# A change to a kernel

A Trainium2 kernel in raw Bass. Each change is traced through the code before it is run; then its result is given, and at the end why.

## The inputs

From the reference program:

~~~python
D_MODEL = 1024
BATCH = 1
SEQ = 512
DEPTH = 1
HEAD_DIM = 128
HEADS_PER_GROUP = 4
DILATION_GROUPS = ((128, 1), (512, 4), (2048, 16))
N_GROUPS = 3
ATT_WIDTH = HEADS_PER_GROUP * HEAD_DIM
QKV_WIDTH = N_GROUPS * ATT_WIDTH
BAND_BLOCK = 128
LRU_WIDTH = D_MODEL
LRU_BLOCKS = 16
LRU_BLOCK_DIM = LRU_WIDTH // LRU_BLOCKS
CONV_WIDTH = 4
LRU_C = 8.0
N_BRANCHES = 2
NORM_EPS = 1e-6
NEG_INF = -1e30
SPLIT_SIZES = (QKV_WIDTH, QKV_WIDTH, QKV_WIDTH, ATT_WIDTH, LRU_WIDTH, LRU_WIDTH, N_BRANCHES * D_MODEL)
IN_WIDTH = 3 * QKV_WIDTH + ATT_WIDTH + 2 * LRU_WIDTH + N_BRANCHES * D_MODEL
DEPTH_2 = 2
HEAD_DIM_2 = 64
GM_GROUPS = 4
GM_CHUNK = 128
GM_WIDTH = GM_GROUPS * HEAD_DIM_2
DA_HEADS = 4
DA_QK_DIM = HEAD_DIM_2 // 2
DA_V_DIM = HEAD_DIM_2
DA_QK_WIDTH = DA_HEADS * 2 * DA_QK_DIM
DA_WIDTH = DA_HEADS * DA_V_DIM
NSA_HEADS = 8
NSA_KV_GROUPS = 2
NSA_WIDTH = NSA_HEADS * HEAD_DIM_2
NSA_KV_WIDTH = NSA_KV_GROUPS * HEAD_DIM_2
CMP_LEN = 32
CMP_STRIDE = 16
SLC_LEN = 64
def setup_inputs(seed=0):
    out = dict(first_inputs(seed))
    for name, value in second_inputs(seed + 1).items():
        if name != "x":
            out[name + "_2"] = value
    return out
def setup_inputs(seed=0):
    import zlib
    import numpy as np
    out = dict(_drawn_inputs(seed))
    spreads = {}
    factors = {'b_mod': 4.075,
     'g_pre': 3.17,
     'conv_b': 6.705,
     'b_rg': 64.0,
     'b_ig': 52.069,
     'g_post': 3.913,
     'gm_ln_g_2': 8.0,
     'gm_b_s_2': 2.962,
     'da_lambda_2': 8.0,
     'da_sub_g_2': 6.299,
     'nsa_cmp_pe_2': 48.731}
    for name, (base, spread) in spreads.items():
        noise = np.random.default_rng([zlib.crc32(name.encode()), seed]).standard_normal(out[name].shape)
        drawn = base * np.exp(spread * noise) if base else spread * noise
        out[name] = __import__('jax').numpy.asarray(drawn.astype(out[name].dtype))
    for name, factor in factors.items():
        out[name] = (out[name] * factor).astype(out[name].dtype)
    return out
~~~

## The kernel

This version passes the check below. Parts that the changes do not touch are left out, as marked.

~~~python
import math
import numpy as np
import concourse.bass as bass
from concourse import mybir
F32 = mybir.dt.float32
F32R = mybir.dt.float32r
ALU = mybir.AluOpType
ACT = mybir.ActivationFunctionType
AX = mybir.AxisListType.X
NEG = -1.0e30
BIG = 3.0e38
EPS = 1e-6
# ... lines 13 to 69 left out
    def up(self, key, by=1):
        self.n += by
        self.new[key] = self.n
        return self.sem, by
# ... lines 74 to 77 left out
class Eng(Sig):
# ... lines 79 to 81 left out
    def up(self, key, lets=None):
        if lets is not None:
            self.let[lets] = (self.name, key)
        return super().up(key)
    def wait_ge(self, sig, key):
        v = sig.value(key)
        if v > self.seen.get(sig.name, 0):
            self.e.wait_ge(sig.sem, v)
            self.seen[sig.name] = v
class Banks:
    def __init__(self, tiles, old):
        self.t, self.turn, self.held, self.at, self.let = tiles, {}, [None] * 8, {}, old.get("let", {})
# ... lines 94 to 97 left out
        before, self.held[i], self.at[key] = self.held[i], key, i
# ... lines 99 to 107 left out
    def add(name, w, c0, n, k0=0, nk=NK, kind="split"):
# ... lines 109 to 206 left out
NSA_ITEMS = [(c, b, br) for c in range(4) for b in (3, 0, 2, 1) for br in range(2)]
ALL = (0, 1, 2, 3, 4, 5, 6, 7)
B_DENSE, B_AUX = (0, 1, 2, 3), (4, 5, 6, 7)
# ... lines 210 to 216 left out
def build(nc, A, out, old):
    new = {}
    pe, act, dve, pool, sp = (Eng(nc, e, n, old, new) for e, n in (
# ... lines 220 to 222 left out
    def sig(name):
        return Sig(nc, name, old, new)
    sb_at = [(nc.sbuf_base + 63) // 64 * 64]
    def sb(name, cols, dt=F32, at=None):
        off = sb_at[0] if at is None else at
        t = nc.alloc_sbuf_tensor_at(name, [128, cols], dt, offset=off)
        if at is None:
            sb_at[0] += cols * 4
        assert off + cols * 4 <= nc.sbuf_usable_end, (name, off)
        return t
    ps = Banks([nc.alloc_psum_tensor(f"bank{i}", [128, 512], F32) for i in range(8)], old)
    x = sb("x", NK * S)[:, :].rearrange("p (c s) -> p c s", c=NK)
    at_h = sb_at[0]
    h_hi, h_lo = (sb(n, NK * S, F32R)[:, :].rearrange("p (c s) -> p c s", c=NK) for n in ("h_hi", "h_lo"))
    at_a = sb_at[0]
# ... lines 238 to 242 left out
    for n in RES:
        cst[n] = res[:, o:o + RESW.get(n, 128)]
        o += RESW.get(n, 128)
# ... lines 246 to 251 stand in the diff
    csil = small[:, 0:16]
    mod = [small[:, 16:40], small[:, 40:112], small[:, 112:184]]
    amul = small[:, 184:240]
    mu, hg, gp = amul[:, 16:24], amul[:, 24:32], amul[:, 8:16]
# ... lines 256 to 263 stand in the diff
    xs = [sb(f"xs{i}", 1024, at=at_h + 8192 + 4096 * i) for i in range(4)]
    vs = [sb("vs0", 128, at=at_h + 24576)] + [tmp[4][:, 128 * i:128 * i + 128] for i in (3, 0, 1, 2)]
    sqs = [sb(f"sqs{i}", 1024, at=at_h + 4096 * i) for i in range(2)]
    xn = [sb(f"xn{c}", 512, at=at_h + 16384 + 2048 * c) for c in range(NK)]
    msum = [sb(f"msum{q}", 512, at=phase0 + 32768 + 2048 * q) for q in range(2)] * 2
    cb = [sb(f"cb{k}", 128, at=phase0 + 32768 + 4096 + 512 * k) for k in range(NK)]
    mw = [sb(f"mw{q}", 4096, at=(at_a + 16384 * q) if q < 2 else (phase0 + 16384 * (q - 2)))[:, :].rearrange(
        "p (k n) -> p k n", k=NK) for q in range(4)]
    outin = sb("outin", NK * S, at=phase0)[:, :].rearrange("p (c s) -> p c s", c=NK)
    phase1 = phase0 + NK * S * 4
    here = carve(phase1)
    upad = [here(f"upad{i}", 516) for i in range(2)]
    uc, lsg = ([here(f"{n}{i}", 512) for i in range(4)] for n in ("uc", "sg"))
    la, ii = ([here(f"{n}{i}", 512) for i in range(2)] for n in ("la", "ii"))
    la += [sb(f"la{i}", 512, at=at_a + 2048 * (4 + i)) for i in (2, 3)]
    ii += [sb(f"ii{i}", 512, at=at_a + 16384 + 2048 * (4 + i)) for i in (2, 3)]
    wrg, wig = here("wrg", 1024), here("wig", 1024)
    here = carve(phase1)
    gm, q_a, k_a = here("gm", 1280), here("q_a", 1536), here("k_a", 1536)
    vf = sb("vf", 512, at=phase1 + 2048)
    qk2 = [[q_a, k_a], [sb("q_b", 1536, at=at_a + 8192), sb("k_b", 1536, at=at_a + 24576)]]
    vg = here("vv", 3 * 4 * 256)[:, :].rearrange("p (g t n) -> p g t n", g=3, t=4)
    Es = [here(f"E1_{i}", 512) for i in range(8)]
    ast, amx, atx = [here(f"ast{i}", 64) for i in range(2)], here("amx", 64), here("atx", 64)
    mg = [sb(f"mg{i}", 512, at=phase1 + 5120 + 2048 * i) for i in range(6)]
    rs2 = mg[0]
    here = carve(phase0)
    l2t = here("l2t", 1024 + 64)
    NC_, NS_, CC, CS = l2t[:, 0:512], l2t[:, 512:1024], l2t[:, 1024:1056], l2t[:, 1056:1088]
    pcT = sb("pcT", 1024, at=phase0)
    gmb, wsT = here("gmb", 256), here("wsT", 512)
# ... lines 295 to 305 stand in the diff
    lamt = here("lamt", 200)
# ... lines 307 to 312 stand in the diff
    xa = sb("xa", 1024, at=at_a)
    gmu = sb("gmu", 1024, at=at_a + 16384)
    gx = sb("gx", 1024, at=at_a + 16384)
    dat = sb("dat", 1024, at=at_a + 4096)
    dq = sb("dq", 1024, at=at_a + 16384 + 4096)
    dk = sb("dk", 1024, at=at_a + 8192)
    DE = E5 + [sb(f"E2_{7 + i}", 512, at=at_a + 16384 + 8192 + 2048 * i) for i in range(2)] + exs[1:]
    swaps = [sb(f"swap{i}", 512, at=at_a + 16384 * i + 12288) for i in range(2)]
    groups = vector_rows(A)
    vcol, col, vspan = {}, 0, []
    for g in groups:
# ... lines 324 to 327 left out
        vspan.append((first, col))
# ... lines 329 to 334 left out
    index = {n: i for i, n in enumerate(names)}
    split = [i for i, n in enumerate(names) if units[n][3] != "raw"]
    extra = {index[n] for n in names if n[0] == "dq" or n[0] == "g" and n[2] == 0 and n[1] != ("f", 0, 0)}
    place_of, prior, holder = {index["wo", 2]: 3, index["wo", 3]: 4}, {}, [None] * 5
    w_his += [sb("w_hi3", 2048, F32R, at=phase1 + 17408), sb("w_hi4", 2048, F32R, at=at_a + 8192)]
    w_los += [sb("w_lo3", 2048, F32R, at=phase1 + 25600), sb("w_lo4", 2048, F32R, at=at_a + 24576)]
    for n_, i in enumerate(i for i in split if i not in extra and i not in place_of):
# ... lines 342 to 368 left out
    def sp_raw(limit):
        while upto["sp"] <= min(limit, len(names) - 1):
            i = upto["sp"]
            parts, nk, n, kind = units[names[i]]
            if i >= 2:
                if i - 2 in place_of:
                    sp.wait_ge(w_lo, (i - 2, halves(i - 2) - 1))
                else:
                    sp.wait_ge(pe, unit_end[names[i - 2], 0])
            for part, o0, w, *at_k in parts:
                k0, k1 = (at_k[0], at_k[0] + part[4]) if at_k else (0, nk)
                nc.sync.dma_start(view(raw[i % 2], nk, n)[:, k0:k1, o0:o0 + w], wview(*part)).then_inc(
# ... lines 381 to 390 left out
    def act_w(name, ahead=1, last=1):
        for i, h in due("act", name, ahead, last):
# ... lines 393 to 397 left out
            if i in extra and names[i][0] == "g" and names[i][1][2]:
                act.wait_ge(pe, ("ns", names[i][1][1], 31, 1))
# ... lines 400 to 404 left out
            nc.scalar.activation(o, r, ACT.Copy).then_inc(*w_hi.up((i, h)))
    def dve_w(name, ahead=1, last=1):
        for i, h in due("dve", name, ahead, last):
            dve.wait_ge(w_hi, (i, h))
            o, r = half(w_los[place_of[i]], i, h)
            nc.vector.tensor_tensor(o, r, half(w_his[place_of[i]], i, h)[0].bitcast(F32), ALU.subtract).then_inc(
# ... lines 411 to 494 left out
    def acc_key(st, i):
        j, k0, nk = pieces[st][i]
        return "acc", st, j, k0 + nk - 1
    def sp_ada(st, i):
        j, k0, nk = pieces[st][i]
        w, c0, _ = plan[st][j]
        _, t, landed = ada_slot(st, i)
        same = [m for m in range(i) if ada_slot(st, m)[1] is t]
        if same:
            sp.wait_ge(dve, acc_key(st, same[-1]))
        elif st == ("f", 1, 0):
            sp.wait_ge(dve, acc_key(("f", 0, 1), i - 4))
        nc.sync.dma_start(view(t, nk, 512), wview(w, c0, 512, k0, nk)).then_inc(*landed.up((st, i), 16))
    def dve_ada(st, i):
        j, k0, nk = pieces[st][i]
# ... lines 510 to 553 left out
    COLS = (H0, H1, FULL)
# ... lines 555 to 577 left out
    def act_rstd(st, hv, key, lets, rstd=rstd):
        cols = COLS[hv]
        act.wait_ge(pe, key)
        ln_exp()
        nc.scalar.activation(rstd[:, cols], ps.of(lets)[:, cols], ACT.Ln, scale=1.0 / D, bias=eps_c).then_inc(
            *act.up(("ln", st, hv), lets=lets))
        act.wait_ge(act, PREV)
        nc.scalar.activation(rstd[:, cols], rstd[:, cols], ACT.Exp, scale=-0.5).then_inc(*act.up(("rstd", st, hv)))
    def act_modulate(st, hv, add, h_free, between=None):
        cols = COLS[hv]
        for c in range(NK):
# ... lines 589 to 592 left out
            nc.scalar.activation(h_hi[:, c, cols], y, ACT.Identity, bias=add[:, c:c + 1]).then_inc(*act.up(("hh", st, hv, c)))
            for f in (between or {}).get(c, ()):
                f()
    def dve_modulate(st, hv, mul, add, between=None, rstd=rstd):
        cols = COLS[hv]
        def low(c):
            dve.wait_ge(act, ("hh", st, hv, c))
            nc.vector.scalar_tensor_tensor(h_lo[:, c, cols], tmp[c % 4][:, cols], add[:, c:c + 1],
                                           h_hi[:, c, cols].bitcast(F32), ALU.add, ALU.subtract).then_inc(
# ... lines 602 to 616 left out
    def act_split(key, c, src, by):
        act.wait_ge(dve, by)
        nc.scalar.activation(a_hi[:, c, :], src, ACT.Copy).then_inc(*act.up(("ah",) + key))
    def dve_split(key, c, src):
        dve.wait_ge(act, ("ah",) + key)
        nc.vector.tensor_tensor(a_lo[:, c, :], src, a_hi[:, c, :].bitcast(F32), ALU.subtract).then_inc(*dve.up(("a",) + key))
# ... lines 623 to 676 left out
    def sp_start():
# ... lines 678 to 689 left out
        sp.wait_ge(pool, "wg0")
# ... lines 691 to 783 left out
    def act_chunk(q):
        for c in (2 * q, 2 * q + 1):
# ... lines 786 to 792 left out
            nc.scalar.activation(h_hi[:, c, :], tmp[c % 4][:, :], ACT.Copy).then_inc(*act.up(("hh", "b1", c)))
# ... lines 794 to 852 left out
        at = 424 + 4 * (q % 2)
# ... lines 854 to 864 left out
    def dve_low(q):
        for c in (2 * q, 2 * q + 1):
            dve.wait_ge(act, ("hh", "b1", c))
            nc.vector.tensor_tensor(h_lo[:, c, :], tmp[c % 4][:, :], h_hi[:, c, :].bitcast(F32), ALU.subtract).then_inc(
# ... lines 869 to 903 left out
        elif func in (ACT.Silu, ACT.Sigmoid, ACT.Tanh, ACT.Sqrt, ACT.Gelu_apprx_tanh):
            tables[0] = None
        return func
    def pe_gates_of(c):
        br, bi = bank(("br", c), B_AUX), bank(("bi", c), B_AUX)
        pe.wait_ge(ld_wg, 0)
        pe.wait_ge(dve, ("conv", c))
        nc.tensor.matmul(br[:, :], wrg[:, c * 128:c * 128 + 128], uc[c % 4][:, :], start=True, stop=True).then_inc(
# ... lines 912 to 914 left out
    def act_u(c):
        act.wait_ge(pe, ("U", c))
        act.wait_ge(dve, ("conv", c - 2) if c >= 2 else ("pad", c))
        nc.scalar.activation(upad[c % 2][:, 3:515], ps.of(("U", c))[:, :], ACT.Copy).then_inc(
            *act.up(("u", c), lets=("U", c)))
    def act_gates_of(p):
# ... lines 921 to 927 left out
        for c in (2 * p, 2 * p + 1):
            act.wait_ge(pe, ("br", c))
            if c >= 4:
                act.wait_ge(dve, ("scan", c - 4))
            nc.scalar.activation(la[c % 4][:, :], ps.of(("br", c))[:, :], use(ACT.Tanh), scale=0.5,
                                 bias=half_b[:, c:c + 1]).then_inc(*act.up(("r", c), lets=("br", c)))
# ... lines 934 to 1028 left out
        for ks in ((4, 5), (6, 7)):
# ... lines 1030 to 1062 left out
    def sp_b_ada(s):
        for n, when in enumerate(B_WHEN):
            if when == s + 1:
                if n == 0:
                    sp.wait_ge(dve, ("a", "b", 7))
                if n == 8:
                    sp.wait_ge(pe, ended(("pb", 3)))
# ... lines 1070 to 1240 left out
    def copy_part(e, j, n):
# ... lines 1242 to 1246 left out
        if e is act:
            nc.scalar.activation(o, src, ACT.Copy).then_inc(*act.up(("ap", j, n), lets=("at", j, n)))
        else:
            nc.vector.tensor_copy(o, src).then_inc(*dve.up(("ap", j, n), lets=("at", j, n)))
    def dve_att(j):
# ... lines 1252 to 1274 left out
        def gathered():
# ... lines 1276 to 1288 left out
            nc.vector.tensor_tensor(W.rearrange("p (o e) -> p o e", o=2), mn.unsqueeze(1).to_broadcast((128, 2, 8)),
                                    N.rearrange("p (o e) -> p o e", o=2), ALU.subtract).then_inc(*dve.up(("aw", j)))
# ... lines 1291 to 1319 left out
    def act_att(j):
# ... lines 1321 to 1336 left out
        for i in range(4):
            E = att_E(j, i)[:, 0 if i else 128:256]
            nc.scalar.activation(E, E, ACT.Copy, scale=st[:, 56 + i:57 + i]).then_inc(*act.up(("an", j, i)))
# ... lines 1340 to 1375 left out
    def value_flat(e, key):
        o, src = vf[:, :].rearrange("p (r q) -> p q r", r=4), ps.of(key)[:, :].rearrange("p (q r) -> p q r", r=4)
        e.wait_ge(pe, key)
        if e is act:
            nc.scalar.activation(o, src, ACT.Copy).then_inc(*act.up(("vf",) + key[1:], lets=key))
        else:
            nc.vector.tensor_copy(o, src).then_inc(*dve.up(("vf",) + key[1:], lets=key))
    def value_rows(e, key):
# ... lines 1384 to 1387 left out
        if e is act:
            nc.scalar.activation(o, src, ACT.Copy).then_inc(*act.up(key, lets=t))
# ... lines 1390 to 1420 left out
    def act_attention():
        att = None
        for s, name, j, done in att_sequence():
# ... lines 1424 to 1426 left out
            for m in range(4 if name[0] == "pa" else 2):
# ... lines 1428 to 1432 left out
                if name[0] == "qk" and m == 0:
# ... lines 1434 to 1439 left out
                    nc.scalar.activation(att_q(qk2[jh % 2][0][:, g * 512:g * 512 + 512], g), att_from(ps.of(key)[:, :], g),
                                         ACT.Copy).then_inc(*act.up(("q", jh, g), lets=key))
# ... lines 1442 to 1444 left out
                elif name[0] == "v" and m == 1:
                    act.wait_ge(pe, key)
                    nc.scalar.activation(vg[:, name[2], 2:4, :], ps.of(key)[:, :].rearrange("p (t n) -> p t n", t=2),
                                         ACT.Copy).then_inc(*act.up(name + (1,), lets=key))
# ... lines 1449 to 1468 left out
    def dve_attention():
        att = None
        for s, name, j, done in att_sequence():
# ... lines 1472 to 1474 left out
            for m in range(4 if name[0] == "pa" else 2):
# ... lines 1476 to 1484 left out
                if name[0] == "qk" and m == 1:
# ... lines 1486 to 1489 left out
                    kd, src = qk2[jh % 2][1][:, g * 512:g * 512 + 512], ps.of(key)[:, :]
                    if g:
                        kd, src = att_q(kd, g), att_from(src, g)
                    nc.vector.tensor_copy(kd, src).then_inc(*dve.up(("k", jh, g), lets=key))
# ... lines 1494 to 1519 left out
    def sp_attention():
        sp.wait_ge(dve, acc_key("b", 6))
# ... lines 1522 to 1525 left out
    def pe_out():
        us = {}
        for hv in range(2):
            for q in range(4):
                if hv == 0:
                    us[q] = unit(("wo", q))
                if (hv, q) == (0, 0):
                    dense(("wo", q), [(("wo", c, hv), bank(("wo", c, hv), W_DENSE)) for c in range(2)], us[q], 0, H, NK,
                          lambda k: pe.wait_ge(dve, ("h", "wo", 0, k)), cols=COLS[hv])
# ... lines 1535 to 1542 left out
    def act_wo(c, hv):
        cols = COLS[hv]
# ... lines 1545 to 1548 left out
        nc.scalar.activation(outin[:, c, cols], ps.of(("wo", c, hv))[:, cols], ACT.Copy, scale=gp[:, c:c + 1]).then_inc(
# ... lines 1550 to 1552 left out
        nc.scalar.activation(o[:, cols], ps.of(("wo", c, hv))[:, cols], ACT.Square).then_inc(
            *act.up(("sq", "b2", c, hv), lets=("wo", c, hv)))
    def act_out():
        for c in range(NK):
# ... lines 1557 to 1559 left out
            nc.scalar.activation(h_hi[:, c, :], outin[:, c, :], ACT.Copy).then_inc(*act.up(("hh", "wo", 0, c)))
# ... lines 1561 to 1579 left out
    def dve_wo_split(c):
        dve.wait_ge(act, ("hh", "wo", 0, c))
        nc.vector.tensor_tensor(h_lo[:, c, :], outin[:, c, :], h_hi[:, c, :].bitcast(F32), ALU.subtract).then_inc(
            *dve.up(("h", "wo", 0, c)))
    def dve_x(hv, between):
        cols = COLS[hv]
        def add(c):
            dve.wait_ge(dve, ("on", hv, c))
            nc.vector.tensor_tensor(x[:, c, cols], x[:, c, cols], outin[:, c, cols], ALU.add).then_inc(
                *dve.up(("xo", hv, c)))
        dve.wait_ge(act, ("rstd", "b2", hv))
        for c in range(NK):
            dve.wait_ge(act, ("z", c, hv))
            nc.vector.tensor_tensor(outin[:, c, cols], outin[:, c, cols], rstd[:, cols], ALU.mult).then_inc(
# ... lines 1594 to 1620 left out
    def pe_first(st, units_, ring):
        us = [(name, unit(name), [(key, bank(key, ring)) for key in keys]) for name, keys in units_]
        for hv in range(2):
            for name, u, fills in us:
# ... lines 1625 to 1633 left out
                dense(name, fills if hv else [(None, t) for _, t in fills], u, 0, H, NK,
                      lambda k: pe.wait_ge(dve, ("h", st, hv, k)), cols=COLS[hv], hook=hook)
# ... lines 1636 to 1712 left out
        add = md[:, 48 * i:48 * i + 8]
# ... lines 1714 to 1753 left out
    def dve_ffn(st):
# ... lines 1755 to 1757 left out
        add = md[:, k * 8:k * 8 + 8]
# ... lines 1759 to 1762 left out
        for n, name in ffn_units(st):
# ... lines 1764 to 1779 left out
            elif name[0] == "d":
# ... lines 1781 to 1783 left out
                elif (g, q) != (2, 3):
# ... lines 1785 to 1792 left out
    def sp_ffn(st):
        b4 = before(st)
        for n, name in ffn_units(st):
            sp_raw(index[name] + 2)
            for j in ([0, 1] if n == 0 else [n + 1]):
                if j < len(pieces[st]):
                    if j == 0:
                        if b4 is None:
                            sp.wait_ge(pe, ("wo", 7, 1))
                        elif b4[0] == "m":
                            sp.wait_ge(pe, ended(("o2", b4[1], 1)))
                    sp_ada(st, j)
    ld_da, ld_l2, ld_lam, ld_w2 = sig("da_in"), sig("l2_in"), sig("lam_in"), sig("w2_in")
# ... lines 1806 to 1811 stand in the diff
        return tmp[p % 2 * 2], tmp[p % 2 * 2 + 1]
    def rope_where(l, p):
        if p < 4:
            t = dat[:, 0:512], dat[:, 512:1024]
        else:
            t = NC_, NS_
        every = slice(0, 128)
        if p < 2:
# ... lines 1820 to 1830 stand in the diff
            act.wait_ge(dve, ("rd", l, p - 2))
        nc.scalar.activation(pair(p)[0][:, :], ps.of(key)[:, :], ACT.Copy).then_inc(*act.up(("rq", l, p), lets=key))
    def sp_rope(l, p):
        n = 16 if p < 4 else 32
        sp.wait_ge(act, ("rq", l, p))
        for r in range(0, 128, n):
            o = r ^ n
            nc.sync.dma_start(swaps[p % 2][r:r + n, :], pair(p)[0][o:o + n, :]).then_inc(*swap_in[p % 2].up((l, p), 16))
    def dve_rope(l, p):
        (cos, sin), dsts = rope_where(l, p)
        q0, q1 = pair(p)
        dve.wait_ge(ld_da if p < 4 else ld_l2, l)
        dve.wait_ge(act, ("rq", l, p))
        nc.vector.tensor_tensor(q1[:, :], q0[:, :], cos, ALU.mult).then_inc(*dve.up(("rc", l, p)))
        q0 = swaps[p % 2]
# ... lines 1846 to 1854 stand in the diff
    def pe_da(l):
        od = [None]
        def step(s):
            if s < 16:
                c, b, par = DA_ITEMS[s]
                w = (b + 1) * 128
                for m in range(2):
                    t = bank(("ds", l, s, m), M_SC)
                    pe.wait_ge(dve, ("rd", l, 3))
                    r = slice((par * 2 + m) * 32, (par * 2 + m) * 32 + 32)
# ... lines 1865 to 1867 left out
            if 0 <= n < 16 and n % 2 == 0:
# ... lines 1869 to 1880 left out
                m.then_inc(*pe.up(("dav", l, n + 1)))
# ... lines 1882 to 1900 left out
    def act_da_copy(l, n):
# ... lines 1902 to 1905 left out
        if n >= 4:
            act.wait_ge(pe, ("dav", l, (n - 4) // 2 * 2 + 1))
        nc.scalar.activation(da_P[n % 4][:, 0:w], ps.of(("dt", l, n))[:, 0:w], ACT.Copy).then_inc(
# ... lines 1909 to 1954 left out
    def act_da(l):
        def first_map(n):
# ... lines 1957 to 1960 left out
            nc.scalar.activation(E0, E0, ACT.Copy, scale=sts[n][:, 2:3]).then_inc(*act.up(("dk", l, n)))
        for s in range(22):
# ... lines 1963 to 1977 left out
            if s in (11, 19):
                c = s // 19
                o = dat[:, c * 512:c * 512 + 512]
                act.wait_ge(pe, ("dav", l, 8 * c + 7))
                nc.scalar.activation(o, ps.of(("od", l, c))[:, :], ACT.Copy).then_inc(*act.up(("do", l, c), lets=("od", l, c)))
# ... lines 1983 to 2030 left out
    def act_hidden(l, m):
        t = ps.of(("hb", l, m))
        act.wait_ge(pe, ("hb", l, m))
        nc.scalar.activation(hsum[0:64, :], t[64:128, 0:256], ACT.Copy).then_inc(*act.up(("h1", l, m)))
# ... lines 2035 to 2039 left out
        nc.scalar.activation(z, z, use(ACT.Ln), bias=ones[0:64, 0:1]).then_inc(*act.up(("h4", l, m)))
        act.wait_ge(act, PREV)
        nc.scalar.activation(z, z, use(ACT.Exp), scale=-1.0).then_inc(*act.up(("hs", l, m)))
# ... lines 2043 to 2056 left out
    def act_hidden_turn(l, m):
        act.wait_ge(pe, ("ht", l, m))
        nc.scalar.activation(hid[m][:, :], ps.of(("ht", l, m))[:, 0:128], ACT.Copy).then_inc(
# ... lines 2060 to 2069 left out
    def act_kc(l):
        act.wait_ge(pe, ("hk", l))
        nc.scalar.activation(lamt[:, 0:64], ps.of(("hk", l))[:, 0:64], ACT.Copy).then_inc(*act.up(("ka", l), lets=("hk", l)))
    def pe_kc_turn(l):
        t = bank(("kr", l), M_ROPE)
        pe.wait_ge(act, ("ka", l))
        nc.tensor.matmul(t[:, 0:64], cst["R64"], lamt[:, 0:64], start=True, stop=True).then_inc(*pe.up(("kr", l)))
    def dve_kc(l):
        def g2(a):
            return a.rearrange("p (g c) -> p g c", g=2)
        ka, kb, kc = lamt[:, 0:64], lamt[:, 64:128], lamt[:, 128:192]
        cb, sb2 = (t.unsqueeze(1).to_broadcast((128, 2, 32)) for t in (CC, CS))
        dve.wait_ge(ld_l2, l)
        dve.wait_ge(act, ("ka", l))
        nc.vector.tensor_tensor(g2(kb), g2(ka), cb, ALU.mult).then_inc(*dve.up(("kb", l)))
        dve.wait_ge(pe, ("kr", l))
# ... lines 2086 to 2096 stand in the diff
        pe.wait_ge(act, ("hid", l, 1))
        for g in range(2):
            for hc in range(2):
# ... lines 2100 to 2104 left out
    def dve_vc(l):
        at4 = (128, 2, 4, 64)
        dve.wait_ge(pe, ("hv", l))
        nc.vector.tensor_tensor(VB[:, :].rearrange("p (g q d) -> p g q d", g=2, q=4),
                                ps.of(("hv", l))[:, 0:128].rearrange("p (g d) -> p g d", g=2).unsqueeze(2).to_broadcast(at4),
                                cst["quad"].unsqueeze(1).unsqueeze(3).to_broadcast(at4), ALU.mult).then_inc(
                                    *dve.up(("vb", l), lets=("hv", l)))
    def pe_cs(l, b):
# ... lines 2113 to 2121 stand in the diff
        lC = stl[b % 2][:, 0:8]
        ca = cst["ca"][:, b * 32:b * 32 + 32].unsqueeze(1).to_broadcast((128, 8, 32))
        dve.wait_ge(pe, ("ct", l, b - 1) if b else ("dt", l, 13))
# ... lines 2125 to 2130 left out
        nc.vector.tensor_tensor(e3, e3, lC.unsqueeze(2).to_broadcast((128, 8, 32)), ALU.subtract).then_inc(
# ... lines 2132 to 2147 left out
        nc.vector.tensor_tensor(e3, e3, lC.unsqueeze(2).to_broadcast((128, 8, 32)), ALU.mult).then_inc(
            *dve.up(("cn", l, b)))
    def act_pc(l, b):
        act.wait_ge(pe, ("ct", l, b))
        if b == 0:
            act.wait_ge(dve, ("rd", l, 9))
            act.wait_ge(dve, ("kc", l, 1))
        nc.scalar.activation(pcT[:, :].rearrange("p (g s) -> p g s", g=2)[:, :, b * 128:b * 128 + 128],
                             ps.of(("ct", l, b))[:, 0:256].rearrange("p (g s) -> p g s", g=2), ACT.Copy).then_inc(
                                 *act.up(("pc", l, b), lets=("ct", l, b)))
    def nsa_E(s, par):
        return (E5[0:6] + exs)[2 * (s % 4) + par]
    def nsa_P(s, par):
        return tmp[3 + 2 * (s % 2) + par]
    EC = E5[6]
    def pe_nsa(l):
# ... lines 2164 to 2169 left out
                                    start=start, stop=True, skip_group_check=not start)
        def scores(s):
            c, b, br = NSA_ITEMS[s]
# ... lines 2173 to 2185 stand in the diff
                t = bank(("nt", l, n, par), N_TR)
                pe.wait_ge(dve, ("nn", l, n, par))
                for i in range(b + 1):
                    m = turn(t[:, i * 128:i * 128 + 128], nsa_E(n, par)[:, i * 128:i * 128 + 128])
                m.then_inc(*pe.up(("nt", l, n, par)))
        def values(n):
            c, b, br = NSA_ITEMS[n]
# ... lines 2193 to 2201 left out
            for i in range(b + 1):
                v = vsw[:, i * 256 + br * 128 + g * 64:i * 256 + br * 128 + g * 64 + 64]
# ... lines 2204 to 2263 left out
    def nsa_copy(e, l, n):
        if not 0 <= n < 32:
            return
        par = 1 if e is act else 0
# ... lines 2268 to 2272 left out
        if e is act:
            act.wait_ge(dve, ("rd", l, 9))
            nc.scalar.activation(pt, src, ACT.Copy).then_inc(*act.up(("np", l, n, par), lets=("nt", l, n, par)))
        else:
# ... lines 2277 to 2283 stand in the diff
            w = (b + 1) * 128
            for par in range(2):
                st = sts[2 * (s % 8) + par]
                if s >= 4:
                    dve.wait_ge(pe, ("nt", l, s - 4, par))
                dve.wait_ge(pe, ("ns", l, s, par))
                nc.vector.tensor_tensor_reduce(nsa_E(s, par)[:, 0:w], ps.of(("ns", l, s, par))[:, 0:w],
                                               cst["C"][:, 512 - w:512], -NSC, BIG, ALU.add, ALU.min,
                                               st[:, 0:1]).then_inc(*dve.up(("nm", l, s, par), lets=("ns", l, s, par)))
        def norm(n):
            c, b, br = NSA_ITEMS[n]
# ... lines 2295 to 2298 left out
            for par in range(2):
                st, q = sts[2 * (n % 8) + par], b * 24 + (2 * c + par) * 3 + 1 + br
# ... lines 2301 to 2304 left out
        for s in range(36):
# ... lines 2306 to 2338 left out
            if s in OC_STEP:
                c = OC_STEP.index(s)
                dve.wait_ge(act, ("ah", ("m", l), 4 + c))
                nc.vector.tensor_tensor(a_lo[:, 4 + c, :], ps.of(("oc", l, c))[:, :], a_hi[:, 4 + c, :].bitcast(F32),
                                        ALU.subtract).then_inc(*dve.up(("a", ("m", l), 4 + c), lets=("oc", l, c)))
            for tb2, s0 in ((0, 8), (1, 9)):
# ... lines 2345 to 2348 left out
                if s == s0:
# ... lines 2350 to 2354 left out
                    nc.vector.tensor_tensor(v3, v3, mb, ALU.subtract).then_inc(*dve.up(("g3", l, tb2)))
# ... lines 2356 to 2365 left out
    def act_nsa(l):
        for s in range(36):
            if s == 2:
                act_ce(l, 1)
            if s < 32:
                c, b, br = NSA_ITEMS[s]
# ... lines 2372 to 2376 left out
            if s == 6:
                act.wait_ge(pe, ("bs", l))
                nc.scalar.activation(gmb[:, :], ps.of(("bs", l))[:, 0:256], ACT.Copy).then_inc(*act.up(("gmb", l), lets=("bs", l)))
# ... lines 2380 to 2388 left out
            if s == 5:
                act.wait_ge(pe, ("wt", l))
                act.wait_ge(dve, ("vb", l))
                nc.scalar.activation(wsT[:, :], ps.of(("wt", l))[:, :], ACT.Copy).then_inc(*act.up(("wt", l), lets=("wt", l)))
            if s in OC_STEP:
                c = OC_STEP.index(s)
                act.wait_ge(pe, oc_done(l, c))
                nc.scalar.activation(a_hi[:, 4 + c, :], ps.of(("oc", l, c))[:, :], ACT.Copy).then_inc(
# ... lines 2397 to 2485 left out
    def act_dv(l, tb):
# ... lines 2487 to 2490 left out
        nc.scalar.activation(dvn[:, tb * 256:tb * 256 + 256], ps.of(key)[:, 0:256], ACT.Copy).then_inc(
# ... lines 2492 to 2497 left out
    def act_vv(l):
        act.wait_ge(pe, ("vv", l, 1))
        nc.scalar.activation(vsw[:, 512:1024], ps.of(("vv", l, 1))[:, :], ACT.Copy).then_inc(
            *act.up(("vsw", l, 1), lets=("vv", l, 1)))
    def dve_vv(l):
        dve.wait_ge(pe, ("vv", l, 0))
        nc.vector.tensor_copy(vsw[:, 0:512], ps.of(("vv", l, 0))[:, :]).then_inc(
            *dve.up(("vsw", l, 0), lets=("vv", l, 0)))
    def act_xa(l, m):
        key = ("xa", l, m)
        act.wait_ge(pe, key)
        for g in range(2):
            for par in range(2):
                q = m * 512 + g * 256
                fin = (g, par) == (1, 1)
                nc.scalar.activation(xa[par * 64:par * 64 + 64, q:q + 256], ps.of(key)[g * 64:g * 64 + 64, par:512:2],
                                     ACT.Copy).then_inc(*act.up(key if fin else key + (g, par), lets=key if fin else None))
    def act_mixer(l):
        st, b4 = ("m", l), ("f", l, 0)
        add = mod[1 + l][:, 24:32]
# ... lines 2518 to 2532 left out
        da = act_da(l)
        def steps(n):
            for _ in range(n):
# ... lines 2536 to 2560 stand in the diff
            pass
        act_vv(l)
        act_hidden(l, 1)
# ... lines 2564 to 2567 left out
        for m in range(2):
# ... lines 2569 to 2571 left out
            act.wait_ge(dve, ("rd", l, 9))
            if m == 0:
                nc.scalar.activation(tmp[1][:, :], ps.of(("gv", l, 0))[:, :], ACT.Copy).then_inc(
# ... lines 2575 to 2603 left out
    def dve_mixer(l):
        st, b4 = ("m", l), ("f", l, 0)
        md = mod[1 + l]
        add, gain = md[:, 24:32], md[:, 40:48]
# ... lines 2608 to 2612 left out
        lm = lamt[:, 0:128].rearrange("p (a b) -> p a b", a=4)
        pr = lamt[:, 128:192].rearrange("p (a b) -> p a b", a=2)
# ... lines 2615 to 2620 left out
        nc.vector.scalar_tensor_tensor(lv[:, 4:5], lv[:, 2:3], lam_init, lv[:, 3:4], ALU.add, ALU.subtract).then_inc(
# ... lines 2622 to 2634 left out
        def steps(n):
            for _ in range(n):
                next(da, None)
        steps(3)
        dve_w(("nq", l, 0), 2, 0)
        steps(1)
        dve_rope(l, 4)
# ... lines 2642 to 2658 stand in the diff
        dve_hidden_silu(l, 0)
        dve_w(("kk", l), 2, 0)
        steps(1)
        dve_rope(l, 8)
# ... lines 2663 to 2672 stand in the diff
            pass
        dve_cn(l, 0)
        nsa = dve_nsa(l)
# ... lines 2676 to 2697 left out
        dve_nacc(nxt, 3, 2)
        dve_tail(st, nxt, gain)
    def pool_mixer(l):
# ... lines 2701 to 2717 stand in the diff
        sp.wait_ge(pe, ("t", b4, 7, 1))
        nc.sync.dma_start(dat[:, :], A["k_da"]).then_inc(*ld_da.up(l, 16))
        if plan[b4]:
            sp.wait_ge(dve, acc_key(b4, -1))
        nc.sync.dma_start(lamt[:, 0:128], A["da_lambda_2"][l:l + 1].rearrange("o a b -> o (a b)").to_broadcast(
# ... lines 2723 to 2727 left out
        swap_after = {("dk", l): (0, 1), ("xa", l): (2, 3), ("nq", l, 0): (4, 5), ("nq", l, 1): (6, 7), ("kk", l): (8, 9)}
        for n in names[index["dk", l]:index["vv", l]]:
            sp_raw(index[n] + 2)
            for p in swap_after.get(n, ()):
                sp_rope(l, p)
        sp_cross(l)
        nc.sync.dma_start(tmp[2][:, :], A["gm_w_s_2"][l].rearrange("g t s -> t g s")).then_inc(*ld_ws.up(l, 16))
# ... lines 2735 to 2740 stand in the diff
        i = tb * 2 + hf
        queue.dma_start(out[0, tb * 128:tb * 128 + 128, hf * 512:hf * 512 + 512], end_slot(i)[:, :]).then_inc(
            *outs[i].up(0, 16))
    def pe_columns(hv):
# ... lines 2745 to 2749 left out
        for tb in (2 * hv, 2 * hv + 1):
            cols = slice(tb * 128, tb * 128 + 128)
            nc.tensor.matmul(t[:, tb:tb + 1], nacc[:, cols], ones[:, 0:1], start=True, stop=False)
            m = nc.tensor.matmul(t[:, tb:tb + 1], sq7[:, cols], ones[:, 0:1], start=False, stop=True)
# ... lines 2754 to 2770 left out
    def act_columns(hv):
        act.wait_ge(pe, ("nrm", "end", hv))
        cols = slice(2 * hv, 2 * hv + 2)
        nc.scalar.activation(fin_rs[:, cols], ps.of(("nrm", "end", hv))[:, cols], ACT.Ln, scale=1.0 / D, bias=eps_c).then_inc(
            *act.up(("ln", "end", hv), lets=("nrm", "end", hv)))
        act.wait_ge(act, PREV)
        nc.scalar.activation(fin_rs[:, cols], fin_rs[:, cols], ACT.Exp, scale=-0.5).then_inc(*act.up(("rstd", "end", hv)))
# ... lines 2778 to 2799 left out
    def dve_end():
        b4 = ("f", 1, 1)
        def gain(c, hv=None):
            cols = FULL if hv is None else COLS[hv]
            dve.wait_ge(act, ("sq", "end", c, 2 if hv is None else hv))
            nc.vector.tensor_scalar(x[:, c, cols], x[:, c, cols], V("final_g", c, 1), None, ALU.mult).then_inc(
# ... lines 2806 to 2832 left out
    def sp_end():
        for tb in (0, 1, 3):
            for hf in range(2):
                sp.wait_ge(dve if tb % 2 else act, ("out", tb, hf))
                out_dma(nc.sync, tb, hf)
        for o_ in outs:
            sp.wait_ge(o_, 0)
# ... lines 2840 to 2910 left out
~~~

## The check

Each version is built for the chip and then run in the instruction-level simulator with its race detector on. The run must end, and the outputs must be finite and agree with the reference within bounds. A version can fail by a data race, a semaphore race, a deadlock, NaN or inf, wrong values, a read of memory that it has not written, or a refusal by the build. The simulator fills memory that was never written with NaN and refuses most reads of bytes that still belong to an earlier tile. The race detector takes semaphore waits and drains, with what follows from them, as order. Queue order serves between TensorE's matmuls and transposes, except in the row-tile case below; on another engine it does not order a compute instruction's write after an earlier compute instruction's read, whatever the distance. It also counts as data races, when nothing orders them, two engines on one PSUM bank and 32-partition quadrant, reads included; two matmuls from different row tiles of one tiling mode into one bank and quadrant; and two Pool instructions in which different Q7 cores both read or both write the same 16 partitions, the cores being counted from each operand's start partition. A wait on an engine's compute instruction covers its earlier compute instructions. Most reads of SBUF or PSUM bytes last written under another tensor's name are refused, padding included.

## Change 1, to the kernel above

~~~diff
--- before.py
+++ after.py
@@ -246,6 +246,7 @@
     ident, ones = cst["ident"], cst["ones"]
     tmp = [sb(f"tmp{i}", 512) for i in range(5)]
     vec, small, rstd, nacc = sb("vec", 480), sb("small", 512), sb("rstd", 512), sb("nacc", 512)
+    at_flip = sb_at[0]
     flip, qpart = sb("flip", 512), sb("qpart", 192)
     phase0 = sb_at[0]
     eps_c = small[:, 448:449]
@@ -256,8 +257,8 @@
     sq7 = tmp[4]
     def carve(start):
         place = [start]
-        def here(name, cols):
-            t = sb(name, cols, at=place[0])
+        def here(name, cols, dt=F32):
+            t = sb(name, cols, dt, at=place[0])
             place[0] += (cols * 4 + 63) // 64 * 64
             return t
         return here
@@ -295,11 +296,12 @@
     dvn = here("dvn", 1024)
     w_his.append(sb("w_hi2", 2048, F32R, at=phase0 + 4352 + 1024 + 2048 + 4096))
     w_los.append(sb("w_lo2", 2048, F32R, at=phase0 + 4352 + 1024 + 2048 + 4096 + 8192))
-    nq = here("nq", 2048)
-    ks, kw = here("ks", 1024), here("kw", 1024)
+    kh = [sb(n, 1024, F32R, at=phase0 + 4352 + 1024 + 2048 + 4096 + 8192 + 4096 * i) for i, n in enumerate(("ksh", "kwh"))]
+    qab = [sb("qa", 2048, F32R, at=phase0 + 4352 + 1024 + 2048 + 4096)]
+    here("qk", 4096)
     at_swf = phase0 + 4352 + 1024 + 2048 + 4096 + 16384
     vsw = here("vsw", 1024)
-    kcz = here("kcz", 128)
+    kc_hi, kc_lo = [here(n, 64, F32R)[:, :] for n in ("kc_hi", "kc_lo")]
     VB = here("VB", 512)
     hid, hsum = [here(f"hid{i}", 128) for i in range(2)], here("hsum", 256)
     gates = here("gates", 96)
@@ -307,6 +309,9 @@
     lv = lamt[:, 192:200]
     E5 = [here(f"E2_{i}", 512) for i in range(7)]
     tmp += [here(f"tmp{i}", 512) for i in (5, 6)]
+    qab.append(here("qb", 2048, F32R))
+    kl = [[sb(f"kl{i}{j}", 512, F32R, at=o) for j, o in enumerate(at)]
+          for i, at in enumerate(((at_flip, phase0 + 4352 + 1024 + 2048), (at_a + 12288, phase0 + 4352 + 1024 + 2048 + 2048)))]
     exs = [sb(f"ex{i}", 512, at=at_a + 16384 * i + 14336) for i in range(2)]
     stl = [small[:, 248 + 16 * i:264 + 16 * i] for i in range(2)]
     sts = [small[:, 384 + 4 * i:388 + 4 * i] for i in range(16)]
@@ -1806,6 +1811,7 @@
     ld_ws, ld_bs = sig("ws_in"), sig("bs_in")
     swap_in = [sig(f"swap{i}_in") for i in range(2)]
     cross_in = [sig(f"cross{i}_in") for i in range(2)]
+    cross_low_in = [sig(f"cross_low{i}_in") for i in range(2)]
     PAIR = {("dq", 0): 0, ("dq", 1): 1, ("dk", 0): 2, ("dk", 1): 3, ("n0", 0): 4, ("n0", 1): 5, ("n1", 0): 6,
             ("n1", 1): 7, ("kk", 0): 8, ("kk", 1): 9}
     def pair(p):
@@ -1820,11 +1826,29 @@
             d = [(every, dq[:, p * 512:p * 512 + 512])]
         elif p < 4:
             d = [(every, dk[:, (p - 2) * 512:(p - 2) * 512 + 512])]
-        elif p < 8:
-            d = [(every, nq[:, (p - 4) * 512:(p - 4) * 512 + 512])]
         else:
-            d = [(every, (ks, kw)[p - 8][:, 0:512])]
+            d = [(every, pair(p)[1][:, :])]
         return t, d
+    def high_of(p, par):
+        r = slice(par * 64, par * 64 + 64)
+        if p < 8:
+            return qab[par][r, (p - 4) * 512:(p - 4) * 512 + 512]
+        return kh[p - 8][r, par * 512:par * 512 + 512]
+    def act_high(l, p):
+        act.wait_ge(dve, ("rx", l, p))
+        for par in range(2):
+            nc.scalar.activation(high_of(p, par), pair(p)[1][par * 64:par * 64 + 64, :], ACT.Copy).then_inc(
+                *act.up(("rh", l, p) if par else ("rh", l, p, 0)))
+    def dve_low_part(l, p):
+        dve.wait_ge(act, ("rh", l, p))
+        for par in range(2):
+            r = slice(par * 64, par * 64 + 64)
+            if p < 8:
+                o = qab[par][64 - par * 64:128 - par * 64, (p - 4) * 512:(p - 4) * 512 + 512]
+            else:
+                o = kl[p - 8][0][r, :]
+            nc.vector.tensor_tensor(o, pair(p)[1][r, :], high_of(p, par).bitcast(F32), ALU.subtract).then_inc(
+                *dve.up(("rd", l, p) if par else ("rd", l, p, 0)))
     def act_rope(l, key, p):
         act.wait_ge(pe, key)
         if p >= 2:
@@ -1846,9 +1870,8 @@
         dve.wait_ge(swap_in[p % 2], (l, p))
         nc.vector.tensor_tensor(q0[:, :], q0[:, :], sin, ALU.mult).then_inc(*dve.up(("rs", l, p)))
         dve.wait_ge(dve, PREV)
-        for i, (r, d) in enumerate(dsts):
-            nc.vector.tensor_tensor(d, q0[r, :], q1[r, :], ALU.add).then_inc(
-                *dve.up(("rd", l, p) if i == len(dsts) - 1 else ("rd", l, p, i)))
+        for r, d in dsts:
+            nc.vector.tensor_tensor(d, q0[r, :], q1[r, :], ALU.add).then_inc(*dve.up(("rd" if p < 4 else "rx", l, p)))
     DSC, NSC = 32.0 ** -0.5, 0.125
     def da_E(n, m):
         return DE[(2 * n + m) % len(DE)]
@@ -2086,11 +2109,13 @@
         nc.vector.tensor_tensor(g2(kc), g2(ps.of(("kr", l))[:, 0:64]), sb2, ALU.mult).then_inc(
             *dve.up(("kcs", l), lets=("kr", l)))
         dve.wait_ge(dve, PREV)
-        dve.wait_ge(pool, ("zn", l))
-        for par in range(2):
-            r = slice(par * 64, par * 64 + 64)
-            nc.vector.tensor_tensor(kcz[r, par * 64:par * 64 + 64], lamt[r, 64:128], lamt[r, 128:192], ALU.add).then_inc(
-                *dve.up(("kc", l, par)))
+        nc.vector.tensor_tensor(kb, kb, kc, ALU.add).then_inc(*dve.up(("kc", l, 0)))
+    def act_kc_high(l):
+        act.wait_ge(dve, ("kc", l, 0))
+        nc.scalar.activation(kc_hi, lamt[:, 64:128], ACT.Copy).then_inc(*act.up(("kch", l)))
+    def dve_kc_low(l):
+        dve.wait_ge(act, ("kch", l))
+        nc.vector.tensor_tensor(kc_lo, lamt[:, 64:128], kc_hi.bitcast(F32), ALU.subtract).then_inc(*dve.up(("kc", l, 1)))
     def pe_vc(l):
         t = bank(("hv", l), N_AUX)
         pe.wait_ge(ld_w2, l)
@@ -2113,9 +2138,12 @@
         t = bank(("cs", l, b), (M_SC[0:1], M_TR, N_AUX, N_AUX)[b])
         pe.wait_ge(dve, ("kc", l, 1))
         for c in range(4):
-            kz = kcz[:, :].rearrange("p (a g c) -> p a g c", a=2, g=2)[:, :, c // 2, :]
-            m = nc.tensor.matmul(t[:, c * 64:c * 64 + 64].rearrange("p (a c) -> p a c", a=2),
-                                 nq[:, c * 512 + b * 128:c * 512 + b * 128 + 128], kz, start=True, stop=True)
+            g = slice(c // 2 * 32, c // 2 * 32 + 32)
+            for par in range(2):
+                r, o = slice(par * 64, par * 64 + 64), t[:, c * 64 + par * 32:c * 64 + par * 32 + 32]
+                q = qab[par][:, c * 512 + b * 128:c * 512 + b * 128 + 128]
+                nc.tensor.matmul(o, q, kc_hi[:, g], start=True, stop=False)
+                m = nc.tensor.matmul(o, q[r, :], kc_lo[r, g], start=False, stop=True)
         m.then_inc(*pe.up(("cs", l, b)))
     def dve_cm(l, b):
         e3 = EC[:, 0:256].rearrange("p (h c) -> p h c", h=8)
@@ -2173,13 +2201,15 @@
             w, g = (b + 1) * 128, c // 2
             pe.wait_ge(dve, ("rd", l, 9))
             pe.wait_ge(cross_in[br], l)
+            pe.wait_ge(cross_low_in[br], l)
             t = [bank(("ns", l, s, par), N_SC) for par in range(2)]
+            q = [qab[par][:, c * 512 + b * 128:c * 512 + b * 128 + 128] for par in range(2)]
+            for par in range(2):
+                nc.tensor.matmul(t[par][:, 0:w], q[par], kh[br][:, g * 512:g * 512 + w], start=True, stop=False)
             for par in range(2):
                 r = slice(par * 64, par * 64 + 64)
-                k0 = (g ^ par) * 512
-                nc.tensor.matmul(t[par][:, 0:w], nq[r, c * 512 + b * 128:c * 512 + b * 128 + 128],
-                                 (ks, kw)[br][r, k0:k0 + w], start=True, stop=True).then_inc(
-                                     *pe.up(("ns", l, s, par)))
+                nc.tensor.matmul(t[par][:, 0:w], q[par][r, :], kl[br][g ^ par][r, 0:w], start=False, stop=True).then_inc(
+                    *pe.up(("ns", l, s, par)))
         def turns(n):
             b = NSA_ITEMS[n][1]
             for par in range(2):
@@ -2277,7 +2307,7 @@
             nc.vector.tensor_copy(pt, src).then_inc(*dve.up(("np", l, n, par), lets=("nt", l, n, par)))
     def oc_done(l, c):
         return ("oc", l, 0) if c == 0 else ("nv", l, 8 * c + 7)
-    OC_STEP = (12, 20, 28, 35)
+    OC_STEP = (12, 20, 32, 35)
     def dve_nsa(l):
         def smallest(s):
             c, b, br = NSA_ITEMS[s]
@@ -2536,25 +2566,35 @@
                 next(da, None)
         for i in range(2):
             steps(1)
+            if i:
+                act_high(l, 5)
             act_rope(l, ("nq", l, i, 0), 4 + 2 * i)
             steps(1)
             act_w(("nq", l, i), 2)
             steps(1)
             act_rope(l, ("nq", l, i, 1), 5 + 2 * i)
-            steps(2)
+            steps(2 if i else 1)
+            act_high(l, 4 + 2 * i)
+            steps(0 if i else 1)
         act_hidden(l, 0)
         steps(1)
+        act_high(l, 7)
         act_rope(l, ("kk", l, 0), 8)
         act_hidden_silu(l, 0)
         steps(1)
         act_w(("kk", l), 2)
         steps(1)
         act_rope(l, ("kk", l, 1), 9)
-        steps(4)
+        steps(2)
+        act_high(l, 8)
+        steps(1)
+        act_high(l, 9)
+        steps(1)
         act_hidden_turn(l, 0)
         steps(2)
         act_kc(l)
         steps(2)
+        act_kc_high(l)
         act_w(("vv", l), 2)
         act_ce(l, 0)
         for _ in da:
@@ -2642,17 +2682,23 @@
         dve_w(("nq", l, 0), 2)
         steps(1)
         dve_rope(l, 5)
-        steps(3)
+        dve_low_part(l, 4)
+        steps(1)
+        dve_low_part(l, 5)
+        steps(2)
         dve_w(("nq", l, 1), 2, 0)
         steps(1)
         dve_rope(l, 6)
         dve_w(("nq", l, 1), 2)
         steps(1)
         dve_rope(l, 7)
+        dve_low_part(l, 6)
         dve_hidden(l, 0)
         gx1 = dve_gx(l, 1)
         for i in range(3):
             steps(1)
+            if i == 0:
+                dve_low_part(l, 7)
             next(gx1)
         for _ in gx1:
             pass
@@ -2663,10 +2709,14 @@
         dve_w(("kk", l), 2)
         steps(1)
         dve_rope(l, 9)
-        steps(5)
+        dve_low_part(l, 8)
+        steps(1)
+        dve_low_part(l, 9)
+        steps(4)
         dve_vv(l)
         dve_kc(l)
         dve_w(("vv", l), 2)
+        dve_kc_low(l)
         steps(1)
         dve_cm(l, 0)
         for _ in da:
@@ -2701,17 +2751,25 @@
         b4 = ("f", l, 0)
         if plan[b4]:
             pool.wait_ge(dve, acc_key(b4, -1))
-        nc.gpsimd.memset(kcz[:, :], 0.0).then_inc(*pool.up(("zn", l)))
         pool.wait_ge(ld_ws, l)
         w4 = tmp[2][:, :].rearrange("p (g s) -> p g s", g=4)
         for g in range(4):
             nc.gpsimd.tensor_tensor(w4[:, g, :], w4[:, g, :], cst["tril"], ALU.mult).then_inc(*pool.up(("tril", l, g)))
     def sp_cross(l):
-        for n, kd in enumerate((ks, kw)):
-            sp.wait_ge(dve, ("rd", l, 8 + n))
+        for n in range(2):
+            sp.wait_ge(act, ("rh", l, 8 + n))
+            for par in range(2):
+                r, o = slice(64 - par * 64, 128 - par * 64), slice(par * 64, par * 64 + 64)
+                nc.sync.dma_start(kh[n][r, par * 512:par * 512 + 512].bitcast(F32),
+                                  kh[n][o, par * 512:par * 512 + 512].bitcast(F32)).then_inc(
+                    *cross_in[n].up(l, 16))
+        sp.wait_ge(dve, ("rd", l, 9))
+    def sp_cross_low(l):
+        sp.wait_ge(pe, ("dav", l, 15))
+        for n in range(2):
             for par in range(2):
                 r, o = slice(par * 64, par * 64 + 64), slice(64 - par * 64, 128 - par * 64)
-                nc.sync.dma_start(kd[r, 512:1024], kd[o, 0:512]).then_inc(*cross_in[n].up(l, 16))
+                nc.sync.dma_start(kl[n][1][r, :].bitcast(F32), kl[n][0][o, :].bitcast(F32)).then_inc(*cross_low_in[n].up(l, 16))
     def sp_mixer(l):
         b4 = ("f", l, 0)
         sp_raw(index["dq", l] + 2)
@@ -2735,6 +2793,8 @@
         nc.sync.dma_start(tmp[0][0:1, 0:512], A["gm_b_s_2"][l:l + 1].rearrange("o g t -> o (g t)")).then_inc(*ld_bs.up(l, 16))
         for n in names[index["vv", l]:index["o2", l, 1] + 1]:
             sp_raw(index[n] + 2)
+            if n == ("vv", l):
+                sp_cross_low(l)
     outs = [sig(f"out{i}") for i in range(8)]
     fin_rs = rstd[:, 0:4]
     def out_dma(queue, tb, hf):
~~~

### Trace

1. Hunks in order.
- `at_flip` records the offset of `flip`.
- `here` gains a dtype.
- `nq`, `ks`, `kw`, `kcz` go. New F32R tiles: `kh` (ksh, kwh), `qa`, `kc_hi`, `kc_lo`. `here("qk", 4096)` keeps the space.
- `qb` (F32R, 2048 columns) and four `kl` tiles on reused bytes.
- Two semaphores `cross_low_in`.
- `rope_where` for p≥4 adds in place into `pair(p)[1]`. New `high_of`, `act_high`, `dve_low_part`.
- Key "rx" for p≥4; "rd" moves to `dve_low_part`.
- The compressed key is split into hi and lo.
- `pe_cs`: two F32R matmuls per (c, par) into one bank.
- `scores`: a hi pass and a lo pass.
- `OC_STEP` 28 becomes 32.
- Calls inserted in `act_mixer` and `dve_mixer`.
- Pool memset of `kcz` removed; `sp_cross` rewritten; `sp_cross_low` added and called.

2. Bytes from phase0. `l2t` 4352, `gmb` 1024, `wsT` 2048, so `dvn` spans 7424..11520. `qk` spans 11520..27904, the same 16384 bytes as `nq`+`ks`+`kw`. `qa` is 11520..19712, over `w_hi2`. `ksh` is 19712..23808 and `kwh` 23808..27904, over `w_lo2`. `kc_hi`+`kc_lo` take 512 bytes, as `kcz` did. Growth is `qb`, 8192 bytes; the total cannot be formed because phase0 and several sizes are left out. `kl[0][0]` lies on `flip`, `kl[0][1]` on `dvn` 7424..9472, `kl[1][1]` on 9472..11520, `kl[1][0]` at at_a+12288, which is `swaps[0]`.

3. Query layout. For p=4, `act_high` writes `qa[0:64, 0:512]` from rows 0:64 and `qb[64:128, 0:512]` from rows 64:128. `dve_low_part` writes par=0 into `qa[64:128]` and par=1 into `qb[0:64]`. Both tiles get all 128 rows, and p=4..7 fill columns 0..2048. The two inputs of the subtract start at the same partition (0, then 64); only the output moves, so the different-quadrant input rule is not touched. `dve.wait_ge(act, ("rh", l, p))` names the second copy and covers the first.

4. Does `pair(p)[1]` get overwritten too early? `act_rope` waits `("rd", l, p - 2)`, now raised by the last reader of `pair(p-2)[1]`. DVE order: rope 4, rope 5, low 4, low 5, rope 6, rope 7, low 6, low 7. Rope 6 writes `q1` after `dve.wait_ge(act, ("rq", l, 6))`, and rq 6 waited on rd 4. The write follows both reads by semaphore.

5. Cycle check. ACT: rope 4, rope 5, high 4, high 5, rope 6 (needs rd 4, which needs rh 4, issued earlier), rope 7 (rd 5, needs rh 5), high 6, high 7, rope 8 (rd 6), rope 9 (rd 7), high 8, high 9. Each rh needs only rx of the same p. SP issues `sp_rope` 8, 9 before `sp_cross` waits rh 8. These keys form a chain. The `steps` generators are partly left out.

6. Key layout. `high_of(8, 0)` is `ksh[0:64, 0:512]`, `high_of(8, 1)` is `ksh[64:128, 512:1024]`. `sp_cross` copies par=0 into rows 64:128, columns 0:512, and par=1 into rows 0:64, columns 512:1024. Block g then holds group g's hi on both halves. The DMA reads what ACT wrote, after rh; DVE only reads the same source. Two increments give 32 and `scores` waits `cross_in[br]` at the key's last value. Values: (q_hi+q_lo)·k_hi in the 128-row matmul, plus q_hi·k_lo; `kl[br][g ^ par]` at rows r gives group g for all four (g, par), as the old `k0` did.

7. `kl[1][0]` on `swaps[0]`. Written by low 9 after rh 9, which follows rx 9; that DVE instruction covers rs 8 and rx 8, the last users of `swaps[0]` in the layer. Read by `sp_cross_low` after `sp.wait_ge(dve, ("rd", l, 9))`. The write into `dvn` bytes waits `("dav", l, 15)`, the last DA value matmul by its index. The last readers of `flip` and the release of `w_hi2`/`w_lo2` are left out.

8. Legality. The DMAs bitcast both sides to F32, so the rule that a float32r destination casts, which would demand GpSimd, is avoided on SP. ACT and DVE writing F32R matches the form of `h_hi`/`h_lo` in dtype, and each start offset is a multiple of 4. Whether the build accepts DMA-written bytes as an F32R matmul operand: the Trainium skill does not say. `pe_cs` outputs are 128 partitions by 32 columns, both operands F32R with equal start rows.

9. `kc`. `kb += kc` follows `dve.wait_ge(dve, PREV)`; `act_kc_high` waits kc 0; `dve_kc_low` waits kch; `pe_cs` waits `("kc", l, 1)`, which covers kch and, as a later DVE instruction, rd 4..7. The removed `zn` wait guarded only `kcz`. All of `kc_hi` and `kc_lo` is written. The 128-row product needs the key on both halves of `kb`; the old code read `lamt[r, 64:128]` for both par, consistent with that.

10. `scores` banks. `t[0]` and `t[1]` are separate banks. The hi matmuls use all 128 rows. The lo matmul for par=0 uses rows 0:64 into `t[0]`, par=1 rows 64:128 into `t[1]`. Each bank receives one 128-row matmul and one 64-row matmul per step, so the two row tiles go to different banks. Bank reuse at later steps goes through the DVE read and `lets`.

11. `pe_cs` bank. One `t` serves all c and par. For c=0:
- par=0: 128-row matmul into `t[:, 0:32]`, then `q[0:64]`·`kc_lo[0:64]` into the same columns, a 64-row tile at row 0.
- par=1: 128-row matmul into `t[:, 32:64]`, then `q[64:128]`·`kc_lo[64:128]`, a 64-row tile at row 64.
c=1 gives columns 64:96 and 96:128, c=3 gives 192:224 and 224:256, alternating row 0 and row 64. Written-bits are sound: each `start=True` clears bits only after the earlier group has closed.

12. Are the row-0 and row-64 matmuls ordered? Both write all four quadrants of the same bank, in the same 64-row tiling mode. The only wait in the printed function is `pe.wait_ge(dve, ("kc", l, 1))` before the loop, and the only increment is on the last `m`. The Trainium skill, "PSUM — Partial Sum Buffer", states that different row tiles may not access one bank at once, disjoint columns or not, and that software must synchronise them. The check says queue order does not serve across row tiles and takes only waits and drains as order. The 128-row matmul between them is neither a wait nor a drain. The old loop used only 128-row matmuls against the zero-padded `kcz`, which is what kept it clear of this. The pair at b=0, c=0 is unordered on every schedule.

13. `OC_STEP` 32 delays the c=2 evacuation; `oc_done` needs nv 23, which is earlier. Bank-ring lines for "oc" are left out.

14. Weighing. No printed line shows a build refusal; space and F32R via DMA stay open. Before `pe_cs`, the new accesses close on the waits in steps 4 to 9. The first fault shown is the row-tile conflict in `pe_cs(l=0, b=0)`. The residual doubt is that the detector might treat the intervening full-array matmul as order. The forecast is a data race on the "cs" bank.

Verdict before the run: it fails with a data race (chance of passing: 30 in 100).

### Result

The version failed with a data race.

~~~text
PsumBankConflict: PSUM bank conflict (core 0): PE WRITE(bank3) and the earlier PE WRITE(bank3) both use PSUM bank 3, partitions 0-31, and nothing orders them: the earlier instruction is PE instruction #5242 and engine PE is only synchronized with PE instructions through #5216. PSUM collision: two Tensor Engine matmuls from different row tiles (stationary operands at SBUF partitions 0 and 64, tiling mode 64x128) write the same PSUM bank quadrant (partitions 0-127 and 0-127) without ordering. The PE array runs different row tiles of one tiling mode concurrently; on trn2 this is NRT error 1004 (PSUM_COLLISION) at 4 or more fp32 columns per matmul and silently wrong sums at 1-2 columns.
Prior Instruction I-5991 :  PE Matmult out=[dt.float32@bank3_set:[[512, 128], [1, 32]]] in=[dt.float32r@kc_lo_160_set:[[64, 64], [1, 32]], dt.float32r@qa_156_set:[[2048, 64], [1, 128]]] start_tensor_calc=False stop_tensor_calc=True tile_size=(64, 128) tile_position=(0, 0) 
Current Instruction I-5993 :  PE Matmult out=[dt.float32@bank3_set+32:[[512, 128], [1, 32]]] in=[dt.float32r@kc_lo_160_set+4096:[[64, 64], [1, 32]], dt.float32r@qb_176_set+131072:[[2048, 64], [1, 128]]] start_tensor_calc=False stop_tensor_calc=True tile_size=(64, 128) tile_position=(64, 0) 
~~~

## Trying a fix

Step 12 found this fault. The two 64x128 matmuls at SBUF partitions 0 and 64, I-5991 and I-5993, are the `kc_lo` passes into bank 3. A repair must avoid two row tiles of one tiling mode in one bank and quadrant or order them; since `kc_lo` holds the key on both halves, full-row operands suffice.

~~~diff
--- before.py
+++ after.py
@@ -2141,8 +2141,8 @@
             g = slice(c // 2 * 32, c // 2 * 32 + 32)
             for par in range(2):
-                r, o = slice(par * 64, par * 64 + 64), t[:, c * 64 + par * 32:c * 64 + par * 32 + 32]
+                o = t[:, c * 64 + par * 32:c * 64 + par * 32 + 32]
                 q = qab[par][:, c * 512 + b * 128:c * 512 + b * 128 + 128]
                 nc.tensor.matmul(o, q, kc_hi[:, g], start=True, stop=False)
-                m = nc.tensor.matmul(o, q[r, :], kc_lo[r, g], start=False, stop=True)
+                m = nc.tensor.matmul(o, q, kc_lo[:, g], start=False, stop=True)
         m.then_inc(*pe.up(("cs", l, b)))
     def dve_cm(l, b):
~~~

Every matmul of `pe_cs` now takes 128 rows, so no two row tiles meet in the bank. The sum gains q_lo·k_lo, which completes the product, and no bytes, waits or matmuls are added. In `scores` the two lo passes already use separate banks. The remaining risk is a fault hidden later: reuse of the `flip` and `dvn` bytes, or the delayed `OC_STEP` with its left-out bank ring. A pass is more likely than not. Chance of passing: 77 in 100.

The patched version passed the check.

The run confirms that the conflict is gone and the values stay within bounds; the patched version was not run on a chip. The patch cures the fault without added waits, since no row tile is left in `pe_cs`. Two row tiles kept in separate banks, as the low passes of one step in `scores` are, would also satisfy the rule, so full rows and ordering are not the only repairs. Across the steps of `scores` the reuse of banks rests on left-out lines, and there the passing run is the evidence.

## Why change 1 failed

The rule comes from the message and agrees with the Trainium skill, "PSUM — Partial Sum Buffer": different row tiles of one tiling mode must not write one bank and quadrant at once, and software must keep them apart. That page measures the collision error from 4 fp32 columns per matmul up; these write 32, so an overlap would raise it on the chip (not run there). Before the change, zeros in `kcz` let each product take 128 rows.

The trace in hindsight. The cause was right. Steps 11 and 12 decided it. The message settles step 14's doubt: the full-array matmul is not taken as order. The build accepted the space and the DMA-written F32R operands. Steps 5, 7, 10 and 13 rested partly on left-out lines; the patched version leaves that code as it was and passes. Step 14's b=0 is borne out, since `qa` carries no column offset; l=0 is only likely, since the message does not print l.

To carry over. When matmuls take partition slices such as `q[r, :]`, list the bank, the quadrants, the tiling mode and the start row of each one. Row tiles of one tiling mode that start at different rows need separate banks or quadrants, or a semaphore wait or drain between them, even with disjoint columns and a full-array matmul between them.
